# A change to a kernel

A Trainium2 kernel in raw Bass. Each change is traced through the code before it is run; then its result is given, and at the end why.

## The inputs

From the reference program:

~~~python
D_MODEL = 1024
BATCH = 1
SEQ = 512
DEPTH = 2
HEAD_DIM = 64
D_MIX = D_MODEL
N_META = 16
BLOCK = 128
PAD = BLOCK - N_META
ROPE_THETA = 500000.0
ROPE_DIM = HEAD_DIM // 4
NEG = -1e30
DSA_HEADS = 4
IDX_HEADS = 4
IDX_DIM = 64
TOPK_MAX = 256
FOX_HEADS = 4
GLA_HEADS = 4
GLA_DK = 64
GLA_DV = 128
GLA_RANK = 16
GLA_TAU = 16.0
GLA_CHUNK = 64
D_FF = ((8 * D_MODEL + 3 * 256 - 1) // (3 * 256)) * 256
IN_SPLITS = (
    DSA_HEADS * HEAD_DIM, HEAD_DIM, HEAD_DIM,
    IDX_HEADS * IDX_DIM, IDX_HEADS, IDX_DIM,
    FOX_HEADS * HEAD_DIM, FOX_HEADS * HEAD_DIM, FOX_HEADS * HEAD_DIM, FOX_HEADS,
    GLA_HEADS * GLA_DK, GLA_HEADS * GLA_DK, GLA_HEADS * GLA_DV, GLA_HEADS * GLA_DV, GLA_RANK,
)
N_IN = sum(IN_SPLITS)
kernel_name = 'hybrid_dsa_fox_gla_block'
_drawn_inputs = setup_inputs
def setup_inputs(seed: int = 0) -> dict:
    key = jax.random.key(seed)
    ks = jax.random.split(key, 16)
    f32 = jnp.float32
    def normal(k, shape, scale):
        return jax.random.normal(k, shape, f32) * scale
    def gain(k, shape):
        return 1.0 + 0.02 * jax.random.normal(k, shape, f32)
    return {
        'x': normal(ks[0], (BATCH, SEQ, D_MODEL), 1.0),
        'meta_tokens': normal(ks[1], (N_META, D_MODEL), 1.0),
        'attn_norm': gain(ks[2], (DEPTH, D_MODEL)),
        'w_in': normal(ks[3], (DEPTH, D_MODEL, N_IN), D_MODEL ** -0.5),
        'dsa_q_norm': gain(ks[4], (DEPTH, HEAD_DIM)),
        'dsa_k_norm': gain(ks[5], (DEPTH, HEAD_DIM)),
        'fox_q_norm': gain(ks[6], (DEPTH, HEAD_DIM)),
        'fox_k_norm': gain(ks[7], (DEPTH, HEAD_DIM)),
        'fox_f_bias': 2.0 + normal(ks[8], (DEPTH, FOX_HEADS), 0.1),
        'gla_gate_w2': normal(ks[9], (DEPTH, GLA_RANK, GLA_HEADS * GLA_DK), GLA_RANK ** -0.5),
        'gla_gate_b': normal(ks[10], (DEPTH, GLA_HEADS * GLA_DK), 0.1),
        'gla_out_norm': gain(ks[11], (DEPTH, GLA_DV)),
        'w_out': normal(ks[12], (DEPTH, D_MIX, D_MODEL), D_MIX ** -0.5),
        'ffn_norm': gain(ks[13], (DEPTH, D_MODEL)),
        'w_gate_up': normal(ks[14], (DEPTH, D_MODEL, 2 * D_FF), D_MODEL ** -0.5),
        'w_down': normal(ks[15], (DEPTH, D_FF, D_MODEL), D_FF ** -0.5),
    }
def setup_inputs(seed=0):
    import zlib
    import numpy as np
    out = dict(_drawn_inputs(seed))
    spreads = {}
    factors = {'dsa_q_norm': 8.0,
     'dsa_k_norm': 8.0,
     'fox_q_norm': 8.0,
     'fox_k_norm': 8.0,
     'gla_out_norm': 4.125}
    for name, (base, spread) in spreads.items():
        noise = np.random.default_rng([zlib.crc32(name.encode()), seed]).standard_normal(out[name].shape)
        drawn = base * np.exp(spread * noise) if base else spread * noise
        out[name] = jnp.asarray(drawn.astype(out[name].dtype))
    for name, factor in factors.items():
        out[name] = (out[name] * factor).astype(out[name].dtype)
    return out
~~~

## The kernel

This version passes the check below. Parts that the changes do not touch are left out, as marked.

~~~python
from contextlib import ExitStack
import numpy as np
import concourse.bass as bass
from concourse import mybir
F32 = mybir.dt.float32
F32R = mybir.dt.float32r
BF16 = mybir.dt.bfloat16
I32 = mybir.dt.int32
ALU = mybir.AluOpType
ACT = mybir.ActivationFunctionType
AX = mybir.AxisListType
DEPTH, D, SEQ, META = 2, 1024, 512, 16
NB = 5
BLK = -(-(META + SEQ) // NB)
N = -(-NB * BLK // 4) * 4
HALF = N // 2
NT = META + SEQ
CUT = NT // 2
QB = 128
NQ = 1 + SEQ // QB
KT = D // 128
FF = 2816
MF = FF // 128
# ... lines 24 to 28 left out
DKIK, IQ, SMALL, DQ, FQ, FK, FV, GQ, GK, GV, GG = 0, 1, 3, 4, 6, 8, 10, 12, 14, 16, 20
N_PROJ, N_OUT, N_GU, N_DN = 24, KT, 2, 3 * KT
UNITS = N_PROJ + N_OUT + N_GU + N_DN
U_OUT, U_GU, U_DN = N_PROJ, N_PROJ + N_OUT, N_PROJ + N_OUT + N_GU
STREAM = DEPTH * UNITS
DN_PARTS = (8, 8, 6)
GROUPS_7 = MF - 1
PAIRS = KT // 2
BLOCK = PAIRS * 128
RAW_B21, RAW_B11, RAW_B22, RAW_B12 = range(4)
SUM_P, SUM_V, SUM_R, SUM_T = range(4)
FORM_F1, FORM_F4, FORM_F5, FORM_F3 = range(4)
PRODUCTS = ("a22_b22", "f1_v", "a21_b12", "f5_r", "f3_b11", "a11_t", "f4_p")
# ... lines 42 to 45 left out
P_ATT, P_FFN, P_DQ, P_DK, P_FQ, P_FK, P_GO, P_GB, P_FB, P_W2 = 0, 8, 16, 17, 18, 19, 20, 21, 23, 24
# ... lines 47 to 84 left out
NORM_ORDER = [DKIK, DQ, DQ + 1, FQ, FQ + 1, FK, FK + 1] + [GV + h for h in range(4)]
# ... lines 86 to 138 left out
AUX_KINDS = ("prenorm", "norm", "rope", "turn_tile", "gate", "index", "logits", "turn", "meta_turn", "turn_k", "gla_att", "gla_out",
             "gla_kv", "back")
WIDE_KINDS = ("prenorm", "norm", "rope", "turn_tile", "gate", "turn_k", "gla_att", "gla_out")
# ... lines 142 to 149 left out
        before = {}
# ... lines 151 to 200 left out
def has_part(engine, step):
    if step[0] != "proj":
        return engine in ON[step[0]]
    _, k, hf, p = step
# ... lines 205 to 210 left out
ORDER, AUX, AUX_BEGUN = [], [], []
# ... lines 212 to 218 left out
SQUARES = {k: n for n, k in enumerate(NORM_ORDER)}
# ... lines 220 to 226 left out
TOKENS = [slice(0, NT)] * (DEPTH - 1) + [slice(META, META + SEQ)]
# ... lines 228 to 233 left out
        self.sq_ready = sem(f"sq_ready_of{l}")
        self.sq_whole = sem(f"sq_whole_of{l}")
        self.sq_split = sem(f"sq_split_of{l}")
        self.summed = sem(f"summed_of{l}")
# ... lines 238 to 275 left out
        self.sum_hi = sem(f"sum_hi_of{l}")
        self.sum_split = sem(f"sum_split_of{l}")
        self.acc_free = sem(f"acc_free_of{l}")
# ... lines 279 to 286 left out
        self.pv_summed = sem("pv_summed")
        self.rt_summed = sem("rt_summed")
        self.group_hi = sem("group_hi")
        self.group_lo = sem("group_lo")
        self.product_done = sem("product_done")
# ... lines 292 to 298 left out
        self.group_loaded = [sem(f"group_loaded{b}") for b in range(2)]
def loads_before(l, n):
    return l * ((GROUPS_7 + n % 2) // 2) + (n + 1) // 2
def hybrid_block(nc, hT, weights, groups, params, consts, out):
    with ExitStack() as ctx:
# ... lines 304 to 335 left out
        sqb = sb("sqb", [128, 2, N])
        with ExitStack() as split_sums:
            sum_parts = sb("sum_parts", [128, 2, N], F32R, split_sums)
        rnb = sb("rnb", [128, 2, N])
        rstd = sb("rstd", [128, NT])
# ... lines 341 to 411 left out
        half_done = sem("half_done")
# ... lines 413 to 418 left out
        sv = GroupSems(sem)
# ... lines 420 to 429 left out
        def wide(l, b):
            return two_banks(b, CUT) if len(PARTS[l]) == 2 else bank(b, SEQ)
        def tokens(l, ap):
            return halves(ap) if len(PARTS[l]) == 2 else ap[:, TOKENS[l]]
# ... lines 434 to 462 left out
        def group_slot(n):
            if n % 2:
                return raw4[:, 0], hi_a, sums_a, sums_lo_a, lo_raw_a
            return raw4[:, 1], hi_b, sums_b, sums_lo_b, lo_raw_b
# ... lines 467 to 474 left out
        def _(sp):
            def load_unit(n, b):
                sp.wait_ge(split_done, n + 1)
                sp.dma_start(raw[:, b].rearrange("p k n -> p (k n)"), weights[n]).then_inc(raw_loaded[b], 16)
# ... lines 479 to 481 left out
            load_unit(0, 0)
# ... lines 483 to 485 left out
            load_unit(1, 1)
            sp.dma_start(cst[:, C_BLK:], consts[:, C_BLK:]).then_inc(cst_loaded, 16)
            sp.dma_start(par_all[:, 0, P_FFN:], params[0, :, P_FFN:]).then_inc(par_rest, 16)
            for l in range(1, DEPTH):
                sp.dma_start(par_all[:, l], params[l]).then_inc(par_rest, 16)
            for b in range(2):
                load_unit(2 + b, b)
            for l in range(DEPTH):
                ev, g0 = layer[l], l * GROUPS_7
                def proj(k, hf, p):
                    load_unit(l * UNITS + k + 4, k % 2)
# ... lines 497 to 507 left out
                        row = at + 16 * hh
                        sp.dma_start(xnb[row:row + 16, 0], feat[ROPE_ROWS[hh], place(k)]).then_inc(ev.packed[n], 16)
                def spread(n):
                    sp.wait_ge(ev.roped, n + 1)
                    for k in ROPED[n]:
                        for hh in range(2):
                            row = group_rows(k)[1] + 16 * hh
                            sp.dma_start(feat[ROPE_ROWS[hh], place(k)], xnb[row:row + 16, 0]).then_inc(ev.spread[n], 16)
                do = dict(proj=proj, gather=gather, spread=spread)
                for step in ORDER[l][DMAE]:
                    do[step[0]](*step[1:])
                for n in range(N_PROJ + 4, U_DN):
                    load_unit(l * UNITS + n, n % 2)
                for n in range(1, GROUPS_7 + 1):
                    if n == 1:
                        sp.wait_ge(ev.acc_free, 2 + 1)
                    elif n == 2:
                        sp.wait_ge(sv.forms_ready, (l + 1) * PAIRS)
                    else:
                        sp.wait_ge(sv.group_lo, 3 * (g0 + n - 3) + 1)
                    sp.dma_start(group_slot(n)[0].rearrange("p b n -> p (b n)"),
                                 groups[l * GROUPS_7 + n - 1]).then_inc(sv.group_loaded[n % 2], 16)
                sp.wait_ge(sv.product_done, len(PRODUCTS) * (g0 + GROUPS_7 - 1))
                for n in range(U_DN, UNITS + (4 if l < DEPTH - 1 else 0)):
                    load_unit(l * UNITS + n, n % 2)
                    if l < DEPTH - 1 and n == U_DN + 3:
                        sp.wait_ge(sv.hidden, (l + 1) * MF)
                        sp.dma_start(cst[:, C_COS:C_CAU], consts[:, C_COS:C_CAU]).then_inc(cst_loaded, 16)
            for k in range(KT):
                sp.wait_ge(layer[-1].acc_free, ACC_FFN + k + 1)
                if k < KT - 1:
                    sp.dma_start(out[k * 128:(k + 1) * 128, :], h[:, k, META:META + SEQ]).then_inc(stored, 16)
            rows, half = slice((KT - 1) * 128, KT * 128), SEQ // 2
            sp.dma_start(out[rows, 0:half], h[:, KT - 1, META:META + half]).then_inc(stored, 16)
            sp.wait_ge(layer[-1].acc_free, ACC_FFN + KT + 1)
# ... lines 543 to 545 left out
        def _(pool):
            pool.sem_inc(split_done, 2)
            def split_unit(n, b):
                pool.wait_ge(hi_done, n + 1)
                nc.gpsimd.tensor_tensor(wlo[:, b], raw[:, b], whi[:, b].bitcast(F32),
                                        ALU.subtract).then_inc(split_done, 1)
            for l in range(DEPTH):
                ev, g0 = layer[l], l * GROUPS_7
                split, zeroed = [2 + l * UNITS], [0]
                def proj(k, hf, p):
                    split_unit(l * UNITS + k + 2, k % 2)
# ... lines 557 to 564 left out
                def masks():
                    if l:
                        pool.wait_ge(half_done, 4 + 2 * l * UNITS)
# ... lines 568 to 616 left out
                def square(k):
                    pool.wait_ge(ev.sq_whole, SPLIT_SQUARES.index(k) + 1)
                    pool.wait_ge(ev.sq_ready, SQUARES[k] + 1)
                    nc.gpsimd.tensor_tensor(sq_parts[:, 0], sqb[:, 0], sq_parts[:, 1].bitcast(F32), ALU.subtract).then_inc(ev.sq_split, 1)
                do = dict(proj=proj, square_parts=square, masks=masks, clear_fox=clear_fox, spread_sums=spread_sums, clear_even=clear_even,
                          clear_gla_even=clear_gla_even, clear_gla_odd=clear_gla_odd)
                for b in range(2):
                    if l == 0:
# ... lines 625 to 633 stand in the diff
                        pool.wait_ge(half_done, l * (2 * UNITS) + 4 + 2 * (U_GU + 2))
                    elif n > 2:
                        pool.wait_ge(sv.product_done, len(PRODUCTS) * (g0 + n - 2))
# ... lines 637 to 642 stand in the diff
        def _(pe):
            pe.sem_inc(half_done, 4)
            for l in range(DEPTH):
                ev, par, g0 = layer[l], par_all[:, l], l * GROUPS_7
                ident, ones = cols(C_ID, 128), cols(C_ONE, 128)
                def job_begin(job):
                    p, _, before = AUX[l][job]
                    for q, n in before:
# ... lines 651 to 665 left out
                def unit_part(b, n, bank_no, hf, parts, x, order=range(KT), first=True, last=True, waits={}):
                    if hf == 0:
                        pe.wait_ge(hi_done, l * UNITS + (n + 1))
# ... lines 669 to 672 left out
                    if hf == 0:
                        pe.wait_ge(split_done, l * UNITS + (n + 3))
                    low_pass(n, b, bank_no, parts[hf], x, order, last).then_inc(half_done, 2 // len(parts))
# ... lines 676 to 679 left out
                def prenorm(which):
                    b0, done = job_begin(("prenorm", which))
                    if which == 0:
                        pe.wait_ge(h_done, l * KT + KT)
                    else:
                        pe.wait_ge(ev.sum_split, 1)
                        for hf, cut in enumerate(PARTS[l]):
                            for part in range(2):
                                ins = nc.tensor.matmul(bank(b0 + hf, cut.stop - cut.start), ones_r[:, 0:128],
                                                       sum_parts[:, part, cut], start=(part == 0), stop=(part == 1))
                        ins.then_inc(done, 1)
                        return
                    for hf, cut in enumerate(PARTS[0]):
                        ins = nc.tensor.matmul(bank(b0 + hf, cut.stop - cut.start), ones_r[:, 0:128].bitcast(F32), rnb[:, 0, cut],
                                               start=True, stop=True)
                    ins.then_inc(done, 1)
                def first_halves():
                    halves_now = proj_halves(l)[:3 if l else 2]
                    x_first = l * (2 * KT)
                    pe.wait_ge(hi_done, l * UNITS + 1)
# ... lines 700 to 714 left out
                    else:
                        for ks in (range(KT - 1), (KT - 1,)):
                            for n, hf in halves_now:
                                pe.wait_ge(layer[l - 1].acc_free, ACC_FFN + KT - 1 + PROJ_AT[l][(n, hf)] // 2)
                                pe.wait_ge(hi_done, l * UNITS + n + 1)
# ... lines 720 to 723 left out
                    for n, hf in halves_now:
                        pe.wait_ge(split_done, l * UNITS + (n + 3))
                        low_pass(n, n, PROJ_AT[l][(n, hf)], proj_cut(l, n, hf), x_tiles, range(KT), True).then_inc(half_done, 2 if proj_first(l, n) else 1)
                    return [("proj", n, hf, p) for n, hf in halves_now for p in range(PIECES)] + [("prenorm", 0)]
                def proj(k, hf, p):
# ... lines 729 to 731 left out
                    if p == 0:
                        if begins:
                            pe.wait_ge(hi_done, l * UNITS + (k + 1))
# ... lines 735 to 744 left out
                    if begins:
                        pe.wait_ge(split_done, l * UNITS + (k + 3))
                    for n in range(KT):
                        ins = nc.tensor.matmul(o, wlo[:, k % 2, n], xhi[:, n, cut], start=False, stop=(n == KT - 1))
                    ins.then_inc(half_done, 2 if proj_first(l, k) else 1)
# ... lines 750 to 775 left out
                def turn_tile(k):
# ... lines 777 to 781 left out
                    for i in range(NQ):
                        col = b0 * 512 + i * 128
                        of = tokens_of(i) if i else slice(0, QB)
# ... lines 785 to 921 left out
                def out(part):
                    if part < 2:
                        if part == 0:
                            pe.wait_ge(ev.feat_ready, 2 * N_PROJ)
                            pe.wait_ge(ev.gla_split, 4)
                        pe.wait_ge(hi_done, l * UNITS + (U_OUT + part + 1))
                        pe.wait_ge(split_done, l * UNITS + (U_OUT + part + 3))
# ... lines 929 to 944 left out
                    for n in range(2):
                        for hf in range(len(parts)):
                            ks = mixer_tiles[1] if (n, hf) in early else range(KT)
                            high_pass(n, n, 2 * n + hf, parts[hf], mix_tiles, ks, (n, hf) not in early)
                            low_pass(n, n, 2 * n + hf, parts[hf], mix_tiles, ks, True).then_inc(half_done, 2 // len(parts))
                do = dict(prenorm=prenorm, proj=proj, norm=norm, rope=rope, turn_tile=turn_tile, turn_k=turn_k, gate=gate,
# ... lines 951 to 957 left out
                with pe.Fori(1, N_OUT // 2) as j:
                    for b in range(2):
                        pe.wait_ge(ev.acc_free, j * 2 + (b + 1))
                        for hf in range(len(parts)):
                            unit_part(b, j * 2 + (U_OUT + b), 2 * b + hf, hf, parts, mix_tiles)
                for ks in (range(KT - 1), (KT - 1,)):
                    for n in range(2):
                        pe.wait_ge(ev.acc_free, N_OUT + n + 1)
                        pe.wait_ge(hi_done, l * UNITS + (U_GU + n + 1))
                        for hf in range(len(parts)):
# ... lines 968 to 978 stand in the diff
                width = HALF_WIDTH[l]
                pe.wait_ge(sv.forms_ready, (l + 1) * PAIRS)
                def even_x(cut):
                    return lambda i: (xhi[:, 2 * i, cut], xlo[:, 2 * i, cut])
                def odd_tiles(cut):
                    return lambda i: (xhi[:, 2 * i + 1, cut], xlo[:, 2 * i + 1, cut])
                def form(f):
                    return lambda i: (fhi[:, i, f, 0:width], flo[:, i, f, 0:width])
                def product(bank_no, high, low, x, begins):
                    for i in range(PAIRS):
                        of = slice(i * 128, (i + 1) * 128)
                        for t in range(2):
                            nc.tensor.matmul(bank(bank_no, width), high[:, of], x(i)[t], start=(begins and i == 0 and t == 0),
                                             stop=False, skip_group_check=True)
                    return [(low[:, i * 128:(i + 1) * 128], x(i)[0]) for i in range(PAIRS)]
                def low_products(bank_no, pairs):
                    for n, (low, x) in enumerate(pairs):
                        ins = nc.tensor.matmul(bank(bank_no, width), low, x, start=False, stop=(n == PAIRS - 1), skip_group_check=True)
                    return ins
                for n in range(1, GROUPS_7 + 1):
                    _, hi, _, sums_lo, lo_raw = group_slot(n)
                    at, seen = group_banks(n), 3 * (g0 + n - 1)
                    if n == 2:
                        pe.wait_ge(ev.acc_free, ACC_FFN)
                    elif n > 2:
                        pe.wait_ge(sv.gate_scaled, l * MF + n - 1)
                    pe.wait_ge(sv.group_hi, seen + 1)
                    rest = product(at["x"], hi[:, 1], lo_raw[:, 1], odd_tiles(t2), True)
                    pe.wait_ge(sv.group_lo, seen + 1)
                    low_products(at["x"], rest).then_inc(sv.product_done, 1)
                    pe.wait_ge(sv.group_hi, seen + 2)
                    rest = product(at["z"], hi[:, 3 + SUM_V], sums_lo[:, SUM_V], form(FORM_F1), True)
                    pe.wait_ge(sv.group_lo, seen + 2)
                    low_products(at["z"], rest).then_inc(sv.product_done, 1)
                    pe.wait_ge(sv.snapped, 2 * (g0 + n) - 1)
                    rest = product(at["x"], hi[:, 2], lo_raw[:, 2], even_x(t2), False)
                    low_products(at["x"], rest).then_inc(sv.product_done, 1)
                    pe.wait_ge(sv.group_hi, seen + 3)
                    rest = product(at["y"], hi[:, 3 + SUM_R], sums_lo[:, SUM_R], form(FORM_F5), True)
                    pe.wait_ge(sv.group_lo, seen + 3)
                    low_products(at["y"], rest).then_inc(sv.product_done, 1)
                    pe.wait_ge(sv.snapped, 2 * (g0 + n))
                    rest = product(at["z"], hi[:, 0], lo_raw[:, 0], form(FORM_F3), False)
                    low_products(at["z"], rest).then_inc(sv.product_done, 1)
                    rest = product(at["v"], hi[:, 3 + SUM_T], sums_lo[:, SUM_T], even_x(t1), True)
                    low_products(at["v"], rest).then_inc(sv.product_done, 1)
                    pe.wait_ge(sv.u_ready, g0 + n)
                    rest = product(at["y"], hi[:, 3 + SUM_P], sums_lo[:, SUM_P], form(FORM_F4), False)
                    low_products(at["y"], rest).then_inc(sv.product_done, 1)
                def hidden_tiles(k):
                    return hhi[:, k], hlo[:, k]
                pe.wait_ge(sv.gate_scaled, l * MF + GROUPS_7)
# ... lines 1031 to 1037 left out
                with pe.Fori(1, KT // 2) as j:
                    for b in range(2):
                        pe.wait_ge(ev.acc_free, j * 2 + (ACC_FFN + b - 1))
# ... lines 1041 to 1046 left out
        def _(act):
# ... lines 1048 to 1052 left out
            def x_high(k, gain, of=slice(0, NT)):
                nc.scalar.activation(xhi[:, k, of], h[:, k, of], ACT.Copy, scale=gain).then_inc(xhi_ready, 1)
            def square_of(k, slot, of=slice(0, NT)):
                return nc.scalar.activation(sqb[:, slot, of], h[:, k, of], ACT.Square)
            def round_slot(b):
                return nc.scalar.activation(whi[:, b], raw[:, b], ACT.Copy).then_inc(hi_done, 1)
# ... lines 1059 to 1070 left out
            for l in range(DEPTH):
                ev, par, g0 = layer[l], par_all[:, l], l * GROUPS_7
                half0 = l * (2 * UNITS) + 4
                raw0 = l * (8 * UNITS)
                own = [0]
                def round_unit(n, slot):
                    act.wait_ge(half_done, n * 2 + (half0 - 2))
                    act.wait_ge(raw_loaded[slot], (n - slot) * 8 + (raw0 + 16))
                    round_slot(slot)
                def chain(ins):
                    own[0] += 1
                    ins.then_inc(ev.act_step, 1)
                    act.wait_ge(ev.act_step, own[0])
# ... lines 1084 to 1092 left out
                def prenorm(which):
                    act.wait_ge(cst_loaded, 16)
                    m = l if which else 0
                    rsqrt_mean(("prenorm", which), D, rstd[:], m)
                    nc.scalar.activation(rstd[:, TOKENS[m]], rstd[:, TOKENS[m]], ACT.Exp, scale=-0.5).then_inc(ev.rstd_ready, 1)
# ... lines 1098 to 1142 left out
                def turn_tile(k):
                    b0, taken, _ = wait_done(("turn_tile", k))
# ... lines 1145 to 1158 left out
                def turn_k(t):
                    b0, taken, _ = wait_done(("turn_k", t))
                    nc.scalar.activation(k_gla[:, :, t * 128:(t + 1) * 128], turned(b0), ACT.Copy).then_inc(taken, 1)
                def gate_split():
# ... lines 1163 to 1166 left out
                    for row in (ROW_LR, 0):
                        nc.scalar.activation(lr_parts[row:row + RANK], feat[ROW_LR:ROW_LR + RANK, place(SMALL)],
                                             ACT.Copy).then_inc(ev.gate_hi, 1)
                def gate(t):
                    b0, taken, _ = wait_done(("gate", t))
                    nc.scalar.activation(halves(feat[:, place(GG + 2 + t)]), two_banks(b0), ACT.Identity,
                                         bias=par[:, P_GB + t:P_GB + t + 1]).then_inc(taken, 1)
# ... lines 1174 to 1188 left out
                def part(k):
                    act.wait_ge(ev.normed, NORMS[k] + 1)
                    if k < FK:
                        nc.scalar.activation(q_odd[64:128, k - FQ], feat[64:128, place(k)], ACT.Copy).then_inc(ev.parted, 1)
                        return
                    for hd in (2 * (k - FK), 2 * (k - FK) + 1):
                        r = head_rows(hd)
                        nc.scalar.activation(k_fox[r, hd], feat[r, place(k)], ACT.Copy).then_inc(ev.parted, 1)
                def even_q():
                    act.wait_ge(ev.decayed, 1)
                    act.wait_ge(ev.parted, 6)
                    nc.scalar.activation(feat[0:64, pair(FK)], feat[0:64, pair(GQ)], ACT.Copy).then_inc(ev.even_q_ready, 1)
# ... lines 1201 to 1210 left out
                def index(i, hd):
                    b0, taken, _ = wait_done(("index", i, hd))
# ... lines 1213 to 1233 left out
                def turn(g, i, hd):
                    b0, taken, _ = wait_done(("turn", g, i, hd))
# ... lines 1236 to 1238 left out
                    nc.scalar.activation(probs_t[:, t % 2, 0:i].rearrange("p j q -> p (j q)"), bank(b0, i * QB), ACT.Copy).then_inc(taken, 1)
                def meta_turn(g, i):
                    b0, taken, _ = wait_done(("meta_turn", g, i))
# ... lines 1242 to 1244 left out
                    nc.scalar.activation(p_meta_t[:, n % 2, rows], bank(b0, rows.stop), ACT.Copy).then_inc(taken, 1)
                def gla_out(c):
                    b0, taken, _ = wait_done(("gla_out", c))
                    for a in range(2):
                        ins = nc.scalar.activation(feat[:, place(GV + a):place(GV + a) + 3:2, block_of(c)], bank(b0 + a, 2 * BLK)
                                                   .rearrange("p (h t) -> p h t", h=2), ACT.Copy)
# ... lines 1251 to 1262 left out
                def mixed(g, i):
                    b0, _, _ = wait_done(("back", g, i))
# ... lines 1265 to 1268 left out
                    nc.scalar.activation(mix_hi[:, 2 * g:2 * g + 2, tokens_of(i)],
                                         bank(b0, 2 * QB).rearrange("p (t q) -> p t q", t=2)[:, :, rows_of(i)], ACT.Copy).then_inc(ev.mixed_hi, 1)
                def gla_mix(hd):
                    act.wait_ge(ev.gla_mixed, hd + 1)
                    nc.scalar.activation(mix_hi[:, 4 + hd], feat[:, place(GG + hd)], ACT.Copy).then_inc(ev.gla_hi, 1)
                do = dict(prenorm=prenorm, proj=proj, square=square, square_parts=square, norm=norm, split_k=split_k, split_q=split_q_hi, part=part, even_q=even_q,
                          turn_tile=turn_tile,
                          turn_k=turn_k, gate_split=gate_split, gate=gate, gate_log=gate_log, gate_exp=gate_exp, fox_log=fox_log,
                          index=index, logits=logits, turn=turn, meta_turn=meta_turn, mixed=mixed,
                          gla_out=gla_out, silu=silu, gla_mix=gla_mix)
                for step in ORDER[l][ACTE]:
                    do[step[0]](*step[1:])
                of = TOKENS[l]
                width = HALF_WIDTH[l]
# ... lines 1283 to 1288 stand in the diff
                    x_high(m, par[:, P_FFN + m:P_FFN + m + 1], of)
                    if m >= 2:
                        act.wait_ge(ev.summed, m - 1)
                    else:
                        wait_done(("norm", GV + 3))
                    square_of(m, m % 2, of).then_inc(ev.sq_ready, 1)
                    if m % 2:
                        if m > 1:
                            act.wait_ge(sv.forms_summed, l * PAIRS + m // 2)
                        nc.scalar.activation(odd_x[:, of], h[:, m, of], ACT.Copy,
# ... lines 1299 to 1323 stand in the diff
                def silu_gate(n):
                    act.wait_ge(sv.gate_scaled, l * MF + n + 1)
                    nc.scalar.activation(sg[:, of], sg[:, of], ACT.Silu).then_inc(sv.sg_ready, 1)
# ... lines 1327 to 1334 stand in the diff
                    if n > 1:
                        act.wait_ge(sv.gate_scaled, l * MF + n)
                    snapshot(n, "a22_b22", "x", s0[:, 0:width])
                    silu_gate(n - 1)
                    if n > 2:
                        act.wait_ge(sv.hidden, l * MF + n - 1)
                    snapshot(n, "f1_v", "z", s1[:, n % 2, 0:width])
                    if n < GROUPS_7:
                        sums_high(n + 1)
                act.wait_ge(sv.group_lo, 3 * (g0 + GROUPS_7 - 1) + 1)
                for k in range(EARLY_HID):
                    hidden_high(k)
                for n in (U_DN, U_DN + 1):
                    round_unit(n, n % 2)
                silu_gate(GROUPS_7)
                nc.scalar.preload_act_table_set("natural_log_exp_and_others")
                act.wait_ge(sv.product_done, len(PRODUCTS) * (g0 + GROUPS_7))
                for k in range(EARLY_HID, 2 * EARLY_HID):
                    hidden_high(k)
                round_unit(U_DN + 2, 0)
# ... lines 1355 to 1357 left out
                for m in range(KT):
                    for v in ahead.get(m, (3 * m + 2, 3 * m + 3, 3 * m + 4)):
                        if l < DEPTH - 1 or U_DN + v < UNITS:
                            round_unit(U_DN + v, v % 2)
                    act.wait_ge(ev.acc_free, ACC_FFN + m + 1)
                    if l < DEPTH - 1:
                        x_high(m, par[:, P_NEXT + m:P_NEXT + m + 1])
                        act.wait_ge(h_done, l * KT + (KT + m - 1))
                        square_of(m, m % 2).then_inc(ev.sq_ready, 1)
                    if m == 1:
                        round_unit(U_DN + 7, 1)
        @block.vector
        def _(dve):
            def x_low(k, gain, n, of=slice(0, NT)):
                dve.wait_ge(xhi_ready, n + 1)
                nc.vector.scalar_tensor_tensor(xlo[:, k, of], h[:, k, of], gain, xhi[:, k, of].bitcast(F32), ALU.mult,
                                               ALU.subtract).then_inc(x_ready, 1)
# ... lines 1375 to 1383 left out
            for l in range(DEPTH):
                ev, par, g0 = layer[l], par_all[:, l], l * GROUPS_7
                half0 = l * (2 * UNITS) + 4
                own = [0]
                def chain(ins):
                    own[0] += 1
                    ins.then_inc(ev.dve_step, 1)
                    dve.wait_ge(ev.dve_step, own[0])
                dve.sem_inc(ev.acc_free, 2)
# ... lines 1393 to 1399 left out
                def proj(k, hf, p):
# ... lines 1401 to 1404 left out
                    dve.wait_ge(half_done, half0 + (2 * k + hf + 1))
# ... lines 1406 to 1421 left out
                def rope(n):
# ... lines 1423 to 1429 left out
                    nc.vector.tensor_tensor(x, x, other, ALU.add).then_inc(ev.roped, 1)
                def split_k(m):
                    dve.wait_ge(ev.key_hi, 4 - 2 * m)
                    r = head_rows(m)
                    for hh in (m, 1 - m):
                        nc.vector.tensor_tensor(kk[head_rows(hh), 2 * m + 1, 0:NT], feat[r, place(DKIK), 0:NT],
                                                kk[r, 2 * m, 0:NT].bitcast(F32), ALU.subtract).then_inc(ev.key_split, 1)
                def split_q_lo(n):
# ... lines 1438 to 1440 left out
                    nc.vector.tensor_tensor(split_q(n)[head_rows(1 - hh)], feat[r, place(k), 0:NT], split_q(n)[r].bitcast(F32),
                                            ALU.subtract).then_inc(ev.query_split, 1)
# ... lines 1443 to 1446 left out
                def gate_sum(t):
                    for c in range(NB):
                        of = feat[:, place(GG + 2 + t), block_of(c)]
# ... lines 1450 to 1523 left out
                def select(i):
                    nk = keys_to(i)
                    sc = score[:, i % 2, 0:nk]
                    if nk - TOPK <= 16:
# ... lines 1528 to 1537 left out
                        nc.vector.scalar_tensor_tensor(sc, sc, NEG, causal_to(nk), ALU.mult, ALU.add).then_inc(ev.selected, 1)
                    else:
                        chain(nc.vector.tensor_scalar(score[:, i % 2, 0:nk], score[:, i % 2, 0:nk], TAKEN / 2, NEG, ALU.is_gt, ALU.mult))
                        nc.vector.tensor_tensor(score[:, i % 2, tokens_of(i)], score[:, i % 2, tokens_of(i)],
                                                causal16[:, NT - QB:], ALU.add).then_inc(ev.selected, 1)
                    dve.wait_ge(ev.selected, i)
                def logits(g, i, hd):
# ... lines 1545 to 1559 left out
                    nc.vector.tensor_tensor_reduce(probs[rows, u % 3, 0:nk], ps[rows, at:at + nk], hide, -1.0, -TAKEN,
                                                   ALU.add, ALU.min, stat[rows, 0, w:w + 1]).then_inc(taken, 1)
# ... lines 1562 to 1572 left out
                def mixed(g, i):
                    dve.wait_ge(ev.mixed_hi, GROUPS[l][(g, i)] + 1)
                    b0, taken, _ = wait_done(("back", g, i))
                    tiles = slice(2 * g, 2 * g + 2)
                    nc.vector.tensor_tensor(mix_lo[:, tiles, tokens_of(i)],
                                            bank(b0, 2 * QB).rearrange("p (t q) -> p t q", t=2)[:, :, rows_of(i)],
                                            mix_hi[:, tiles, tokens_of(i)].bitcast(F32), ALU.subtract).then_inc(taken, 1)
                def gla_att(c):
                    b0, taken, _ = wait_done(("gla_att", c))
# ... lines 1582 to 1615 left out
                def gla_lo(hd):
                    dve.wait_ge(ev.gla_mixed, hd + 1)
                    dve.wait_ge(ev.gla_hi, hd + 1)
                    nc.vector.tensor_tensor(mix_lo[:, 4 + hd], feat[:, place(GG + hd)], mix_hi[:, 4 + hd].bitcast(F32),
                                            ALU.subtract).then_inc(ev.gla_split, 1)
# ... lines 1621 to 1626 left out
                of = TOKENS[l]
                t1, t2 = TOKEN_HALVES[l]
                width = HALF_WIDTH[l]
                def forms(i):
                    gain = par[:, P_FFN + 2 * i:P_FFN + 2 * i + 1]
                    f = form_sum[:, :, 0:width]
                    dve.wait_ge(sv.odd_scaled, l * PAIRS + i + 1)
                    if i:
                        dve.wait_ge(sv.forms_hi, l * PAIRS + i)
                    chain(nc.vector.scalar_tensor_tensor(f[:, FORM_F1], h[:, 2 * i, t1], gain, odd_x[:, t1], ALU.mult, ALU.subtract))
                    nc.vector.tensor_tensor(f[:, FORM_F4], odd_x[:, t1], odd_x[:, t2], ALU.add)
                    chain(nc.vector.tensor_tensor(f[:, FORM_F5], f[:, FORM_F1], odd_x[:, t2], ALU.subtract))
                    nc.vector.scalar_tensor_tensor(f[:, FORM_F3], h[:, 2 * i, t2], gain, f[:, FORM_F5], ALU.mult,
                                                   ALU.add).then_inc(sv.forms_summed, 1)
                def forms_low(i):
                    f = form_sum[:, :, 0:width]
# ... lines 1643 to 1666 stand in the diff
                    nc.vector.tensor_tensor(sums[:, SUM_R], sums[:, SUM_P], raw_blocks[:, RAW_B22], ALU.add).then_inc(sv.rt_summed, 1)
                    dve.wait_ge(sv.rt_summed, 2 * (g0 + n) - 1)
                    nc.vector.tensor_tensor(sums[:, SUM_T], sums[:, SUM_R], raw_blocks[:, RAW_B12], ALU.add).then_inc(sv.rt_summed, 1)
                def raw_low(n):
                    raw_blocks, hi, _, _, lo_raw = group_slot(n)
                    dve.wait_ge(sv.group_hi, 3 * (g0 + n) - 2)
                    nc.vector.tensor_tensor(lo_raw[:], raw_blocks[:, RAW_B11:RAW_B12 + 1], hi[:, 0:3].bitcast(F32),
                                            ALU.subtract).then_inc(sv.group_lo, 1)
                def sums_low(n, a, hi_count):
                    _, hi, sums, sums_lo, _ = group_slot(n)
# ... lines 1677 to 1682 stand in the diff
                    nc.vector.tensor_tensor(u_part[:, 0:width], bank(group_banks(n)["y"], width), s0[:, 0:width], ALU.add).then_inc(sv.u_ready, 1)
                def up_second(n):
                    dve.wait_ge(sv.product_done, len(PRODUCTS) * (g0 + n - 1) + DONE["f3_b11"])
                    dve.wait_ge(sv.u_ready, g0 + n)
                    nc.vector.tensor_tensor(up[:, t2], bank(group_banks(n)["z"], width), u_part[:, 0:width], ALU.subtract)
                def gates(n):
                    at = group_banks(n)
                    dve.wait_ge(sv.product_done, len(PRODUCTS) * (g0 + n - 1) + DONE["f4_p"])
                    chain(nc.vector.tensor_tensor(w_part[:, 0:width], bank(at["y"], width), s0[:, 0:width], ALU.add))
                    chain(nc.vector.tensor_tensor(bank(at["v"], width), bank(at["v"], width), w_part[:, 0:width], ALU.subtract))
                    nc.vector.tensor_tensor(halves(sg[:, of]), two_banks(at["v"], width), halves(rstd[:, of]), ALU.mult).then_inc(sv.gate_scaled, 1)
                def up_first(n):
                    dve.wait_ge(sv.snapped, 2 * (g0 + n))
                    chain(nc.vector.tensor_tensor(up[:, t1], w_part[:, 0:width], s1[:, n % 2, 0:width], ALU.subtract))
                def hidden(n):
                    dve.wait_ge(sv.sg_ready, l * MF + n + 1)
                    nc.vector.tensor_tensor(hid[:, n, of], up[:, of], sg[:, of], ALU.mult).then_inc(sv.hidden, 1)
# ... lines 1700 to 1709 stand in the diff
                        dve.wait_ge(half_done, half0 + 2 * (U_GU + 1))
                        nc.vector.tensor_tensor(tokens(l, sg[:]), wide(l, 0), tokens(l, rstd[:]), ALU.mult).then_inc(sv.gate_scaled, 1)
                        dve.wait_ge(half_done, half0 + 2 * (U_GU + 2))
                        dve.wait_ge(sv.sg_ready, l * MF + 1)
                        nc.vector.tensor_tensor(tokens(l, hid[:, 0]), wide(l, 2), tokens(l, sg[:]), ALU.mult).then_inc(sv.hidden, 1)
                        dve.wait_ge(sv.hidden, l * MF + 1)
                        dve.sem_inc(ev.acc_free, 1)
                    else:
                        gates(n - 1)
                    if n < GROUPS_7:
                        rt_sums(n + 1)
# ... lines 1721 to 1723 left out
                    if n < GROUPS_7:
                        raw_low(n + 1)
# ... lines 1726 to 1729 left out
                    if n < GROUPS_7:
                        sums_low(n + 1, SUM_P, 3 * n + 2)
                    up_second(n)
                    if n < GROUPS_7:
                        sums_low(n + 1, SUM_R, 3 * n + 3)
                gates(GROUPS_7)
                up_first(GROUPS_7)
                hidden(GROUPS_7)
# ... lines 1738 to 1741 left out
                for m in range(KT):
                    dve.wait_ge(half_done, half0 + 2 * (U_DN + (m + 5 if m < 2 else 3 * (m + 1))))
                    scaled = (sg, up)[m % 2]
                    if l == DEPTH - 1 and m == KT - 1:
                        for a in (0, SEQ // 2):
                            of = slice(META + a, META + a + SEQ // 2)
                            chain(nc.vector.tensor_tensor(scaled[:, of], wide(l, 2 * (m % 2))[:, a:a + SEQ // 2], rstd[:, of], ALU.mult))
                            nc.vector.tensor_tensor(h[:, m, of], scaled[:, of], h[:, m, of], ALU.add).then_inc(ev.acc_free, 1)
                        continue
                    chain(nc.vector.tensor_tensor(tokens(l, scaled[:]), wide(l, 2 * (m % 2)), tokens(l, rstd[:]), ALU.mult))
                    nc.vector.tensor_tensor(h[:, m, of], scaled[:, of], h[:, m, of], ALU.add).then_inc(ev.acc_free, 1)
                    if l == DEPTH - 1:
                        continue
                    dve.wait_ge(ev.acc_free, ACC_FFN + m + 1)
                    x_low(m, par[:, P_NEXT + m:P_NEXT + m + 1], l * (2 * KT) + (2 * KT + m))
                    dve.wait_ge(ev.sq_ready, len(SQUARES) + KT + m + 1)
                    dve.wait_ge(h_done, l * KT + (KT + m))
                    nc.vector.tensor_tensor(rnb[:, 0, 0:NT], rnb[:, 0, 0:NT], sqb[:, m % 2, 0:NT], ALU.add).then_inc(h_done, 1)
# ... lines 1760 to 1855 left out
~~~

## The check

Each version is built for the chip and then run in the instruction-level simulator with its race detector on. The run must end, and the outputs must be finite and agree with the reference within bounds. A version can fail by a data race, a semaphore race, a deadlock, NaN or inf, wrong values, a read of memory that it has not written, or a refusal by the build. The simulator fills memory that was never written with NaN and refuses most reads of bytes that still belong to an earlier tile. The race detector takes semaphore waits and drains, with what follows from them, as order. Queue order serves between TensorE's matmuls and transposes, except in the row-tile case below; on another engine it does not order a compute instruction's write after an earlier compute instruction's read, whatever the distance. It also counts as data races, when nothing orders them, two engines on one PSUM bank and 32-partition quadrant, reads included; two matmuls from different row tiles of one tiling mode into one bank and quadrant; and two Pool instructions in which different Q7 cores both read or both write the same 16 partitions, the cores being counted from each operand's start partition. A wait on an engine's compute instruction covers its earlier compute instructions. Most reads of SBUF or PSUM bytes last written under another tensor's name are refused, padding included.

## Change 1, to the kernel above

~~~diff
--- before.py
+++ after.py
@@ -625,9 +625,7 @@
                         split_unit(b, b)
                 for step in ORDER[l][POOLE]:
                     do[step[0]](*step[1:])
-                for n in range(N_PROJ + 2, U_DN):
-                    split_unit(l * UNITS + n, n % 2)
-                for n in range(1, GROUPS_7 + 1):
+                def pv_sums(n):
                     raw_blocks, _, sums, _, _ = group_slot(n)
                     pool.wait_ge(sv.group_loaded[n % 2], 16 * loads_before(l, n))
                     if n == 2:
@@ -637,6 +635,12 @@
                     b21 = raw_blocks[:, RAW_B21:RAW_B21 + 1].broadcast_to([128, 2, BLOCK])
                     nc.gpsimd.tensor_tensor(sums[:, SUM_P:SUM_V + 1], raw_blocks[:, RAW_B11:RAW_B22 + 1], b21,
                                             ALU.add).then_inc(sv.pv_summed, 1)
+                for n in range(N_PROJ + 2, U_DN):
+                    split_unit(l * UNITS + n, n % 2)
+                    if n == U_OUT + 5:
+                        pv_sums(1)
+                for n in range(2, GROUPS_7 + 1):
+                    pv_sums(n)
                 for n in range(U_DN, UNITS + (2 if l < DEPTH - 1 else 0)):
                     split_unit(l * UNITS + n, n % 2)
         @block.tensor
@@ -968,11 +972,12 @@
                             for k in ks:
                                 pe.wait_ge(x_ready, l * (2 * KT) + (KT + k + 1))
                                 high_pass(n, n, 2 * n + hf, parts[hf], x_tiles, (k,), k == 0)
-                prenorm(1)
                 for n in range(2):
                     pe.wait_ge(split_done, l * UNITS + (U_GU + n + 3))
                     for hf in range(len(parts)):
                         low_pass(n, n, 2 * n + hf, parts[hf], x_tiles, range(KT), True).then_inc(half_done, 2 // len(parts))
+                    if n == 0:
+                        prenorm(1)
                 for q in range(RING):
                     pe.wait_ge(ev.job_taken[q], AUX_BEGUN[l][q])
                 t1, t2 = TOKEN_HALVES[l]
@@ -1283,6 +1288,20 @@
                 def forms_high(i):
                     act.wait_ge(sv.forms_summed, l * PAIRS + i + 1)
                     nc.scalar.activation(fhi[:, i, :, 0:width], form_sum[:, :, 0:width], ACT.Copy).then_inc(sv.forms_hi, 1)
+                def raw_high(n):
+                    raw_blocks, hi, _, _, _ = group_slot(n)
+                    act.wait_ge(sv.group_loaded[n % 2], 16 * loads_before(l, n))
+                    if n == 2:
+                        act.wait_ge(half_done, half0 + 2 * (U_GU + 2))
+                    elif n > 2:
+                        act.wait_ge(sv.product_done, len(PRODUCTS) * (g0 + n - 2))
+                    nc.scalar.activation(hi[:, 0:3], raw_blocks[:, RAW_B11:RAW_B12 + 1], ACT.Copy).then_inc(sv.group_hi, 1)
+                def sums_high(n):
+                    _, hi, sums, _, _ = group_slot(n)
+                    act.wait_ge(sv.pv_summed, g0 + n)
+                    nc.scalar.activation(hi[:, 3:5], sums[:, SUM_P:SUM_V + 1], ACT.Copy).then_inc(sv.group_hi, 1)
+                    act.wait_ge(sv.rt_summed, 2 * (g0 + n))
+                    nc.scalar.activation(hi[:, 5:7], sums[:, SUM_R:SUM_T + 1], ACT.Copy).then_inc(sv.group_hi, 1)
                 for m in range(KT):
                     round_unit(U_OUT + m + 2, m % 2)
                     act.wait_ge(ev.acc_free, 2 + m + 1)
@@ -1299,25 +1318,15 @@
                                              scale=par[:, P_FFN + m:P_FFN + m + 1]).then_inc(sv.odd_scaled, 1)
                     elif m:
                         forms_high(m // 2 - 1)
+                    if m == 5:
+                        raw_high(1)
+                    elif m == 6:
+                        sums_high(1)
                 act.wait_ge(ev.summed, KT)
                 nc.scalar.activation(sum_parts[:, 0, of], rstd[:, of], ACT.Copy).then_inc(ev.sum_hi, 1)
                 prenorm(1)
                 forms_high(PAIRS - 1)
                 nc.scalar.preload_act_table_set("silu_and_others")
-                def raw_high(n):
-                    raw_blocks, hi, _, _, _ = group_slot(n)
-                    act.wait_ge(sv.group_loaded[n % 2], 16 * loads_before(l, n))
-                    if n == 2:
-                        act.wait_ge(half_done, half0 + 2 * (U_GU + 2))
-                    elif n > 2:
-                        act.wait_ge(sv.product_done, len(PRODUCTS) * (g0 + n - 2))
-                    nc.scalar.activation(hi[:, 0:3], raw_blocks[:, RAW_B11:RAW_B12 + 1], ACT.Copy).then_inc(sv.group_hi, 1)
-                def sums_high(n):
-                    _, hi, sums, _, _ = group_slot(n)
-                    act.wait_ge(sv.pv_summed, g0 + n)
-                    nc.scalar.activation(hi[:, 3:5], sums[:, SUM_P:SUM_V + 1], ACT.Copy).then_inc(sv.group_hi, 1)
-                    act.wait_ge(sv.rt_summed, 2 * (g0 + n))
-                    nc.scalar.activation(hi[:, 5:7], sums[:, SUM_R:SUM_T + 1], ACT.Copy).then_inc(sv.group_hi, 1)
                 def snapshot(n, product, bank_name, to):
                     act.wait_ge(sv.product_done, len(PRODUCTS) * (g0 + n - 1) + DONE[product])
                     nc.scalar.activation(to, bank(group_banks(n)[bank_name], width), ACT.Copy).then_inc(sv.snapped, 1)
@@ -1327,8 +1336,6 @@
                 def hidden_high(k):
                     act.wait_ge(sv.hidden, l * MF + k + 1)
                     nc.scalar.activation(hhi[:, k, of], hid[:, k, of], ACT.Copy).then_inc(sv.hhi_ready, 1)
-                raw_high(1)
-                sums_high(1)
                 for n in range(1, GROUPS_7 + 1):
                     if n < GROUPS_7:
                         raw_high(n + 1)
@@ -1643,24 +1650,6 @@
                     dve.wait_ge(sv.forms_hi, l * PAIRS + i + 1)
                     nc.vector.tensor_tensor(flo[:, i, :, 0:width], f, fhi[:, i, :, 0:width].bitcast(F32),
                                             ALU.subtract).then_inc(sv.forms_ready, 1)
-                chain(nc.vector.memset(rstd[:], 0.0))
-                for m in range(KT):
-                    dve.wait_ge(half_done, half0 + 2 * (U_OUT + m + 1))
-                    nc.vector.tensor_tensor(tokens(l, h[:, m]), wide(l, 2 * (m % 2)), tokens(l, h[:, m]), ALU.add).then_inc(ev.acc_free, 1)
-                    dve.wait_ge(ev.acc_free, 2 + m + 1)
-                    x_low(m, par[:, P_FFN + m:P_FFN + m + 1], l * (2 * KT) + (KT + m), of)
-                    dve.wait_ge(ev.sq_ready, len(SQUARES) + m + 1)
-                    if m:
-                        dve.wait_ge(ev.summed, m)
-                    nc.vector.tensor_tensor(rstd[:, of], rstd[:, of], sqb[:, m % 2, of], ALU.add).then_inc(ev.summed, 1)
-                    if m % 2 and m < KT - 1:
-                        forms(m // 2)
-                    elif m and m % 2 == 0:
-                        forms_low(m // 2 - 1)
-                dve.wait_ge(ev.sum_hi, 1)
-                nc.vector.tensor_tensor(sum_parts[:, 1, of], rstd[:, of], sum_parts[:, 0, of].bitcast(F32), ALU.subtract).then_inc(ev.sum_split, 1)
-                forms(PAIRS - 1)
-                forms_low(PAIRS - 1)
                 def rt_sums(n):
                     raw_blocks, _, sums, _, _ = group_slot(n)
                     dve.wait_ge(sv.pv_summed, g0 + n)
@@ -1677,6 +1666,30 @@
                     dve.wait_ge(sv.group_hi, 3 * g0 + hi_count)
                     nc.vector.tensor_tensor(sums_lo[:, a:a + 2], sums[:, a:a + 2], hi[:, 3 + a:5 + a].bitcast(F32),
                                             ALU.subtract).then_inc(sv.group_lo, 1)
+                chain(nc.vector.memset(rstd[:], 0.0))
+                for m in range(KT):
+                    dve.wait_ge(half_done, half0 + 2 * (U_OUT + m + 1))
+                    nc.vector.tensor_tensor(tokens(l, h[:, m]), wide(l, 2 * (m % 2)), tokens(l, h[:, m]), ALU.add).then_inc(ev.acc_free, 1)
+                    dve.wait_ge(ev.acc_free, 2 + m + 1)
+                    x_low(m, par[:, P_FFN + m:P_FFN + m + 1], l * (2 * KT) + (KT + m), of)
+                    dve.wait_ge(ev.sq_ready, len(SQUARES) + m + 1)
+                    if m:
+                        dve.wait_ge(ev.summed, m)
+                    nc.vector.tensor_tensor(rstd[:, of], rstd[:, of], sqb[:, m % 2, of], ALU.add).then_inc(ev.summed, 1)
+                    if m % 2 and m < KT - 1:
+                        forms(m // 2)
+                    elif m and m % 2 == 0:
+                        forms_low(m // 2 - 1)
+                    if m == 5:
+                        rt_sums(1)
+                    elif m == 6:
+                        raw_low(1)
+                dve.wait_ge(ev.sum_hi, 1)
+                nc.vector.tensor_tensor(sum_parts[:, 1, of], rstd[:, of], sum_parts[:, 0, of].bitcast(F32), ALU.subtract).then_inc(ev.sum_split, 1)
+                forms(PAIRS - 1)
+                sums_low(1, SUM_P, 2)
+                forms_low(PAIRS - 1)
+                sums_low(1, SUM_R, 3)
                 def u_sum(n):
                     dve.wait_ge(sv.product_done, len(PRODUCTS) * (g0 + n - 1) + DONE["f5_r"])
                     dve.wait_ge(sv.snapped, 2 * (g0 + n) - 1)
@@ -1700,10 +1713,6 @@
                 def hidden_low(k):
                     dve.wait_ge(sv.hhi_ready, l * MF + k + 1)
                     nc.vector.tensor_tensor(hlo[:, k, of], hid[:, k, of], hhi[:, k, of].bitcast(F32), ALU.subtract).then_inc(sv.hid_ready, 1)
-                rt_sums(1)
-                raw_low(1)
-                sums_low(1, SUM_P, 2)
-                sums_low(1, SUM_R, 3)
                 for n in range(1, GROUPS_7 + 1):
                     if n == 1:
                         dve.wait_ge(ev.rstd_ready, 2)
~~~

### Trace

1. The diff, hunk by hunk.
 - Pool: the body of the group loop becomes `pv_sums(n)`. `pv_sums(1)` is issued inside the split loop after `n == U_OUT + 5`; groups 2 to 21 stay after it. Touches `split_done`, `group_loaded[1]`, `pv_summed`, `sums_a`.
 - PE: `prenorm(1)` moves from before the two gate/up low passes to between them. Touches `sum_split`, `split_done`, `half_done`.
 - ACT: the definitions of `raw_high` and `sums_high` move up, with `raw_high(1)` at m = 5 and `sums_high(1)` at m = 6. Touches `hi_a`, `group_hi`, `pv_summed`, `rt_summed`.
 - ACT: the old definitions and the two old calls go.
 - DVE: the out loop moves below the definitions of `rt_sums`, `raw_low` and `sums_low`. `rt_sums(1)` runs at m = 5, `raw_low(1)` at m = 6, and the two `sums_low` calls run around `forms_low(PAIRS - 1)`; the old calls go.
 - SP: no hunk.

2. Constants. `N_PROJ` = 24, so `U_OUT` = 24. `N_OUT` = 8, so `U_GU` = 32. `N_GU` = 2, so `U_DN` = 34. `GROUPS_7` = 21. `loads_before(0, 1)` = 0 + 2 // 2 = 1, so `pv_sums(1)` at l = 0 waits for `group_loaded[1]` >= 16.

3. Definitions before use. On ACT, `raw_high` and `sums_high` use `half0`, `g0` and `group_slot`, all bound before the m loop. On DVE the helpers precede the moved loop, and `of`, `t1`, `t2`, `width` are set above it. Operands, engines and dtypes are those of the removed lines, so no new operand form appears. No new buffer is allocated.

4. `group_hi` order. The first three increments on ACT are `raw_high(1)` (1), then the two of `sums_high(1)` (2, 3). DVE waits 1 in `raw_low(1)`, 2 and 3 in the two `sums_low` calls. `group_lo` still rises as raw, P/V, R/T. PE waits `seen + 1`, `+ 2`, `+ 3` keep their meaning.

5. ACT against DVE at m = 5 and 6. ACT at m = 6 `sums_high(1)` waits `rt_summed` >= 2, which DVE raises at its m = 5 in `rt_sums(1)`. DVE at m = 5 first runs its x and square work: it needs `sq_ready` for m = 5 (issued by ACT before `raw_high(1)`). `rt_sums(1)` itself needs `pv_summed` >= 1 from Pool. DVE `raw_low(1)` at m = 6 needs `group_hi` 1, given by ACT at m = 5, and `forms_low(2)`-style work precedes it with its own ACT pair already issued. Between these two engines no cycle appears, provided that `pv_summed` reaches 1.

6. Can Pool reach that increment? The new Pool order is:
 `for n in range(N_PROJ + 2, U_DN): split_unit(l * UNITS + n, n % 2)` and, at n = 29, `pv_sums(1)`.
 The splits at l = 0 are units 0 and 1, then `k + 2` for k up to 23 (units 2 to 25), then 26, 27, 28, 29. Each gives `.then_inc(split_done, 1)` on top of `pool.sem_inc(split_done, 2)`. After unit 29 the total is 2 + 30 = 32. Cross-check: PE reads unit n after `split_done` >= n + 3, and for n = 29 that is 32, so the count agrees.
 Then `pool.wait_ge(sv.group_loaded[n % 2], 16 * loads_before(l, n))` holds Pool until `group_loaded[1]` is 16. Units 30 to 33 are behind it on the same queue.

7. Who raises `group_loaded[1]`? Only the SP group loop, `.then_inc(sv.group_loaded[n % 2], 16)`, with n = 1 first. SP's order is printed without a gap:
 `for n in range(N_PROJ + 4, U_DN): load_unit(l * UNITS + n, n % 2)` then `for n in range(1, GROUPS_7 + 1):`.
 So SP issues loads of units 28, 29, 30, 31, 32, 33 and only afterwards group 1. `load_unit` begins with `sp.wait_ge(split_done, n + 1)`.
 - Unit 28: needs 29, meaning unit 26 split. Reached.
 - Unit 31: needs 32, meaning unit 29 split. Reached.
 - Unit 32: needs 33, meaning unit 30 split. Pool stands at 32.
 - Unit 33: needs 34, meaning unit 31 split.
 SP stops at unit 32.

8. Question: does anything else raise `split_done` from 32 to 33? Printed increments are the initial 2 and those of `split_unit`, all on Pool; Pool's next split is unit 30, behind the blocked wait. The Trainium skill's architecture page says that each engine has its own instruction stream and that engines meet only through semaphores, so nothing lets Pool go round its wait. If a left-out line gave an extra count, the first wait on it would be off for the PE's n + 3 reads and the initial 2, which match exactly with one per unit. So the ring is closed: Pool waits for `group_loaded[1]`, SP waits for `split_done` 33, and each supplies the other's count.

9. The old order for comparison. All splits to unit 33 came before the group 1 wait, so SP passed 33 and 34 and reached the group load. The `acc_free` >= 3 condition of that load is met early in the out phase, so it is not the blocker.

10. What the rest does meanwhile. PE needs `split_done` >= 33 for unit 30 (`U_OUT + 6`), so the out projection stops there too. ACT at m = 5 waits in `raw_high(1)`, whose load never comes. DVE at m = 5 waits `pv_summed` in `rt_sums(1)`. All five streams stand.

11. The PE hunk. `prenorm(1)` waits `sum_split`, which follows `sum_hi` and `summed` = 8. The n = 0 low pass needs `split_done` 35, from unit 32's split. Neither waits for the n = 1 low pass in the printed lines, so this move closes no second ring by itself.

12. Early writes to `hi_a`, `sums_a` and `sums_lo_a` could meet another use of their bytes in the out phase, but their allocation is among the left-out lines. In any case group 1 is never loaded, so none of these writes is reached.

13. Forecast. The circular wait between SP and Pool, unit 32's load against group 1's load, is certain at l = 0 on every schedule and precedes every access that the change newly moves ahead. The version is expected to hang.

Verdict before the run: it deadlocks (chance of passing: 3 in 100).

### Result

The version deadlocked.

~~~text
DeadlockException: Deadlock detected!
simulate(): machine quiescent with 49 timeline(s) still parked — deadlock:
  core 0 I-11288: parked on SemWait { wait: SyncWait { sync_type: semaphore, id: 253, ant_name: Some("group_loaded1"), wait_mode: sem_ge_imm, wait_value: Some(16), wait_reg: None }, receive_overhead_ns: 8 }
  core 0 I-13821: parked on SemWait { wait: SyncWait { sync_type: semaphore, id: 240, ant_name: Some("pv_summed"), wait_mode: sem_ge_imm, wait_value: Some(1), wait_reg: None }, receive_overhead_ns: 7 }
  core 0 I-157: parked on SemWait { wait: SyncWait { sync_type: semaphore, id: 117, ant_name: Some("split_done"), wait_mode: sem_ge_imm, wait_value: Some(33), wait_reg: None }, receive_overhead_ns: 0 }
  core 0 I-3328: parked on SemWait { wait: SyncWait { sync_type: semaphore, id: 117, ant_name: Some("split_done"), wait_mode: sem_ge_reg, wait_value: None, wait_reg: Some("PE_tmp_3325") }, receive_overhead_ns: 29 }
[cut]
~~~

## Trying a fix

Steps 6 to 8 found it: I-11288, likely ACT's wait in `raw_high(1)` for the same load that Pool waits for, is parked on `group_loaded1` >= 16, while I-157, likely SP's load of unit 32, is parked on `split_done` >= 33. `pv_sums(1)` must follow unit 31's split, whose count of 34 releases SP's last unit load. The message is cut.

~~~diff
--- before.py
+++ after.py
@@ -638,5 +638,5 @@
                 for n in range(N_PROJ + 2, U_DN):
                     split_unit(l * UNITS + n, n % 2)
-                    if n == U_OUT + 5:
+                    if n == U_OUT + 7:
                         pv_sums(1)
                 for n in range(2, GROUPS_7 + 1):
~~~

Unit 31's split brings `split_done` to 34, so SP loads units 32 and 33 and then group 1 before Pool needs it. ACT rounds unit 31 ahead of `raw_high(1)` at m = 5, so that split depends on no group work. Splits 32 and 33 stay behind `pv_sums(1)`. The remaining risk is that the early writes to `sums_a`, `hi_a` or `sums_lo_a` meet an older use of their bytes, since their allocations are left out. Chance of passing: 77 in 100.

The patched version passed the check.

The run confirms that the ring between SP and Pool is gone and that no race shows in the simulator; the patched version was not run on a chip. The patch cures the fault. "must follow unit 31's split" holds only for SP's printed order: issuing group 1's load before unit 32's would open the ring too. Given up are two splits of `pv_sums(1)`'s advance. The PE move was not tested alone.

## Why change 1 failed

The code sets the rule: each queue's waits run in order, so a wait may stand only where the queue that feeds it can reach its increment without any count that the wait itself holds back, directly or through other queues. Before the change every split up to unit 33 stood ahead of Pool's wait for group 1, so SP could reach that load. A chip would hang too (not run); the Trainium skill's hang page lists unsatisfiable semaphore waits as a usual cause.

The trace in hindsight. The forecast was right, and steps 6 to 8, which hold, decided it. Step 12 rested on left-out allocations; the failing run does not test those early writes, while the patched version keeps them ahead of their old places and passes the simulator.

To carry over. When a wait for a loaded buffer moves earlier into a loop on one queue, check where the loading queue issues that load, and whether any earlier wait on that queue needs counts the moved wait now holds back.
